# Input projections spread over all eight PSUM banks, with a double-buffered gate, an interleaved high/low split, softplus from |z|, and later layernorm steps

A Trainium2 kernel in raw Bass, reviewed for correctness before it was run.

## The reference

~~~python
import math
import jax, jax.numpy as jnp
from jax import lax
import numpy as np
D_MODEL = 1024
BATCH = 1
SEQ = 512
DEPTH = 1
DEC_BATCH = 1
DEC_SEQ = 32
PAST_LEN = 1024
CHUNK = 64
N_META = 16
CONV_CH = 512
CONV_WIDTH = 31
SB_HEADS = 8
SB_HEAD_DIM = 64
SB_WIDTH = SB_HEADS * SB_HEAD_DIM
MIX_WIDTH = CONV_CH + SB_WIDTH
IN_WIDTH = 2 * CONV_CH + 3 * SB_WIDTH
Q_BLOCK = 128
N_GROUPS = 4
EXPERTS_PER_GROUP = 8
N_EXPERTS = N_GROUPS * EXPERTS_PER_GROUP
TOP_K = 2
D_EXPERT = 256
EPS = 1e-6
kernel_name = 'hymba_conformer_stickbreak_hmoe_stream'
def rmsnorm(x, g):
    xf = x.astype(jnp.float32)
    y = xf * lax.rsqrt(jnp.mean(xf * xf, axis=-1, keepdims=True) + EPS)
    return (y * g.astype(jnp.float32)).astype(x.dtype)
def layernorm(x, g, b):
    xf = x.astype(jnp.float32)
    mu = jnp.mean(xf, axis=-1, keepdims=True)
    var = jnp.mean(jnp.square(xf - mu), axis=-1, keepdims=True)
    y = (xf - mu) * lax.rsqrt(var + EPS)
    return (y * g.astype(jnp.float32) + b.astype(jnp.float32)).astype(x.dtype)
def causal_dwconv(u_hist, w, b):
    y = lax.conv_general_dilated(u_hist, w[:, None, :], window_strides=(1,), padding='VALID',
                                 dimension_numbers=('NWC', 'WIO', 'NWC'),
                                 feature_group_count=CONV_CH)
    return y + b
def sb_block(q, k, v, q_start):
    scale = 1.0 / math.sqrt(SB_HEAD_DIM)
    z = jnp.einsum('bqhd,bkhd->bhqk', q.astype(jnp.float32), k.astype(jnp.float32)) * scale
    t = q_start + jnp.arange(q.shape[1])
    s = jnp.arange(k.shape[1])
    vis = s[None, :] < t[:, None]
    log_keep = jnp.where(vis, jax.nn.log_sigmoid(-z), 0.0)
    later = lax.cumsum(log_keep, axis=3, reverse=True) - log_keep
    w = jnp.where(vis, jnp.exp(jax.nn.log_sigmoid(z) + later), 0.0)
    return jnp.einsum('bhqk,bkhd->bqhd', w, v.astype(jnp.float32))
def stick_breaking(q, k, v, q_start):
    tq = q.shape[1]
    outs = []
    for s0 in range(0, tq, Q_BLOCK):
        s1 = min(s0 + Q_BLOCK, tq)
        n_keys = q_start + s1
        outs.append(sb_block(q[:, s0:s1], k[:, :n_keys], v[:, :n_keys], q_start + s0))
    return jnp.concatenate(outs, axis=1)
def head_rmsnorm(o, g):
    y = o * lax.rsqrt(jnp.mean(o * o, axis=-1, keepdims=True) + EPS)
    b, t = o.shape[0], o.shape[1]
    return y.reshape(b, t, SB_WIDTH) * g.astype(jnp.float32)
def hier_moe(h, w_rg, b_rg, w_re, b_re, w_e_in, w_e_out):
    b, t, d = h.shape
    hf = h.reshape(b * t, d)
    lg = (hf @ w_rg).astype(jnp.float32) + b_rg.astype(jnp.float32)
    p_g = jax.nn.softmax(lg, axis=-1)
    g_sel = jnp.argmax(lg, axis=-1)
    p_g_sel = jnp.max(p_g, axis=-1, keepdims=True)
    le = ((hf @ w_re).astype(jnp.float32) + b_re.astype(jnp.float32)).reshape(-1, N_GROUPS, EXPERTS_PER_GROUP)
    le_sel = jnp.einsum('nge,ng->ne', le, jax.nn.one_hot(g_sel, N_GROUPS, dtype=jnp.float32))
    p_e = jax.nn.softmax(le_sel, axis=-1)
    top_p, top_i = lax.top_k(p_e, TOP_K)
    top_p = top_p / jnp.sum(top_p, axis=-1, keepdims=True)
    expert_id = g_sel[:, None] * EXPERTS_PER_GROUP + top_i
    gates = jnp.sum(jax.nn.one_hot(expert_id, N_EXPERTS, dtype=jnp.float32)
                    * (p_g_sel * top_p)[..., None], axis=1)
    out = jnp.zeros((b * t, d), jnp.float32)
    for e in range(N_EXPERTS):
        gu = hf @ w_e_in[e]
        act = jax.nn.silu(gu[:, :D_EXPERT]) * gu[:, D_EXPERT:]
        out = out + gates[:, e:e + 1] * (act @ w_e_out[e]).astype(jnp.float32)
    return out.astype(h.dtype).reshape(b, t, d)
def layer(x, conv_hist, k_past, v_past, p):
    (g_mix, w_in, conv_w, conv_b, ln_g, ln_b, g_sb, w_out,
     g_ffn, w_rg, b_rg, w_re, b_re, w_e_in, w_e_out) = p
    b, t, _ = x.shape
    h = rmsnorm(x, g_mix)
    proj = h @ w_in
    a_val, a_gate, q, k, v = jnp.split(
        proj, [CONV_CH, 2 * CONV_CH, 2 * CONV_CH + SB_WIDTH, 2 * CONV_CH + 2 * SB_WIDTH], axis=-1)
    u = a_val * jax.nn.sigmoid(a_gate)
    u_hist = jnp.concatenate([conv_hist, u], axis=1)
    a_out = jax.nn.silu(layernorm(causal_dwconv(u_hist, conv_w, conv_b), ln_g, ln_b))
    q = q.reshape(b, t, SB_HEADS, SB_HEAD_DIM)
    k = k.reshape(b, t, SB_HEADS, SB_HEAD_DIM)
    v = v.reshape(b, t, SB_HEADS, SB_HEAD_DIM)
    if k_past is None:
        k_all, v_all, q_start = k, v, 0
    else:
        k_all = jnp.concatenate([k_past, k], axis=1)
        v_all = jnp.concatenate([v_past, v], axis=1)
        q_start = k_past.shape[1]
    b_out = head_rmsnorm(stick_breaking(q, k_all, v_all, q_start), g_sb).astype(x.dtype)
    x = x + jnp.concatenate([a_out, b_out], axis=-1) @ w_out
    x = x + hier_moe(rmsnorm(x, g_ffn), w_rg, b_rg, w_re, b_re, w_e_in, w_e_out)
    return x, k, v, u_hist[:, -(CONV_WIDTH - 1):]
def setup_inputs(seed: int = 0) -> dict:
    key = jax.random.key(seed)
    ks = jax.random.split(key, 24)
    f32 = jnp.float32
    nrm = lambda k, shape, s: jax.random.normal(k, shape, f32) * s
    return {
        'x_prompt': nrm(ks[0], (BATCH, SEQ, D_MODEL), 1.0),
        'x_sample': nrm(ks[1], (DEC_BATCH, DEC_SEQ, D_MODEL), 1.0),
        'cache_k': nrm(ks[2], (DEPTH, DEC_BATCH, PAST_LEN, SB_HEADS, SB_HEAD_DIM), 1.0),
        'cache_v': nrm(ks[3], (DEPTH, DEC_BATCH, PAST_LEN, SB_HEADS, SB_HEAD_DIM), 1.0),
        'cache_conv': nrm(ks[4], (DEPTH, DEC_BATCH, CONV_WIDTH - 1, CONV_CH), 0.5),
        'meta_tokens': nrm(ks[5], (N_META, D_MODEL), 1.0),
        'g_mix': 1.0 + nrm(ks[6], (DEPTH, D_MODEL), 0.02),
        'w_in': nrm(ks[7], (DEPTH, D_MODEL, IN_WIDTH), D_MODEL ** -0.5),
        'conv_w': nrm(ks[8], (DEPTH, CONV_WIDTH, CONV_CH), CONV_WIDTH ** -0.5),
        'conv_b': nrm(ks[9], (DEPTH, CONV_CH), 0.02),
        'conv_ln_g': 1.0 + nrm(ks[10], (DEPTH, CONV_CH), 0.02),
        'conv_ln_b': nrm(ks[11], (DEPTH, CONV_CH), 0.02),
        'g_sb': 1.0 + nrm(ks[12], (DEPTH, SB_WIDTH), 0.02),
        'w_out': nrm(ks[13], (DEPTH, MIX_WIDTH, D_MODEL), MIX_WIDTH ** -0.5),
        'g_ffn': 1.0 + nrm(ks[14], (DEPTH, D_MODEL), 0.02),
        'w_router_group': nrm(ks[15], (DEPTH, D_MODEL, N_GROUPS), D_MODEL ** -0.5),
        'b_router_group': nrm(ks[16], (DEPTH, N_GROUPS), 0.01),
        'w_router_expert': nrm(ks[17], (DEPTH, D_MODEL, N_EXPERTS), D_MODEL ** -0.5),
        'b_router_expert': nrm(ks[18], (DEPTH, N_EXPERTS), 0.01),
        'w_expert_in': nrm(ks[19], (DEPTH, N_EXPERTS, D_MODEL, 2 * D_EXPERT), D_MODEL ** -0.5),
        'w_expert_out': nrm(ks[20], (DEPTH, N_EXPERTS, D_EXPERT, D_MODEL), D_EXPERT ** -0.5),
        'g_final': 1.0 + nrm(ks[21], (D_MODEL,), 0.02),
    }
def reference(x_prompt, x_sample, cache_k, cache_v, cache_conv, meta_tokens,
              g_mix, w_in, conv_w, conv_b, conv_ln_g, conv_ln_b, g_sb, w_out,
              g_ffn, w_router_group, b_router_group, w_router_expert, b_router_expert,
              w_expert_in, w_expert_out, g_final):
    meta = jnp.broadcast_to(meta_tokens[None].astype(x_prompt.dtype), (x_prompt.shape[0], N_META, D_MODEL))
    xp = jnp.concatenate([meta, x_prompt], axis=1)
    xs = x_sample
    kp_l, vp_l, cp_l, ks_l, vs_l, cs_l = [], [], [], [], [], []
    for l in range(DEPTH):
        p = (g_mix[l], w_in[l], conv_w[l], conv_b[l], conv_ln_g[l], conv_ln_b[l], g_sb[l], w_out[l],
             g_ffn[l], w_router_group[l], b_router_group[l], w_router_expert[l], b_router_expert[l],
             w_expert_in[l], w_expert_out[l])
        zero_hist = jnp.zeros((xp.shape[0], CONV_WIDTH - 1, CONV_CH), xp.dtype)
        xp, kp, vp, cp = layer(xp, zero_hist, None, None, p)
        xs, ksn, vsn, csn = layer(xs, cache_conv[l], cache_k[l], cache_v[l], p)
        kp_l.append(kp); vp_l.append(vp); cp_l.append(cp)
        ks_l.append(ksn); vs_l.append(vsn); cs_l.append(csn)
    y_prompt = rmsnorm(xp, g_final)[:, N_META:]
    y_sample = rmsnorm(xs, g_final)
    new_k_prompt = jnp.stack(kp_l)
    new_v_prompt = jnp.stack(vp_l)
    new_conv_prompt = jnp.stack(cp_l)
    new_k_sample = jnp.stack(ks_l)
    new_v_sample = jnp.stack(vs_l)
    new_conv_sample = jnp.stack(cs_l)
    return (y_prompt, y_sample, new_k_prompt, new_v_prompt, new_conv_prompt,
            new_k_sample, new_v_sample, new_conv_sample)
_drawn_inputs = setup_inputs
def setup_inputs(seed=0):
    import zlib
    import numpy as np
    out = dict(_drawn_inputs(seed))
    spreads = {}
    factors = {'conv_ln_b': 3.663,
     'g_ffn': 2.726,
     'b_router_group': 8.0,
     'b_router_expert': 4.091,
     'g_final': 2.749}
    for name, (base, spread) in spreads.items():
        noise = np.random.default_rng([zlib.crc32(name.encode()), seed]).standard_normal(out[name].shape)
        drawn = base * np.exp(spread * noise) if base else spread * noise
        out[name] = __import__('jax').numpy.asarray(drawn.astype(out[name].dtype))
    for name, factor in factors.items():
        out[name] = (out[name] * factor).astype(out[name].dtype)
    return out
~~~

## The kernel before

This version passed the check below.

Parts that the change does not touch are left out, as marked.

~~~python
from contextlib import ExitStack
import concourse.bass as bass
from concourse import mybir
ALU = mybir.AluOpType
ACT = mybir.ActivationFunctionType
AX = mybir.AxisListType
F32 = mybir.dt.float32
F32R = mybir.dt.float32r
BF16 = mybir.dt.bfloat16
I32 = mybir.dt.int32
U32 = mybir.dt.uint32
P = 128
D = 1024
KD = D // P
CC = 512
NI = CC // P
HEADS, HD = 8, 64
META, SEQ, TS, PAST = 16, 512, 32, 1024
TP = META + SEQ
S0 = TP + 16
COLS = S0 + TS
HALF = COLS // 2
ROWS = [P, P, P, P, COLS - 4 * P]
NC = len(ROWS)
TAPS = 31
HIST = TAPS - 1
UW = HIST + TP + HIST + TS
US = HIST + TP
EPS = 1e-6
NEG = -1.0e30
ZCLAMP = 30.0
NG, EPG, NE, FE = 4, 8, 32, 256
TILE = 64
NTILE = COLS // TILE
BIGF = 65536.0
PAIRS = NE // 2
RING = 3
TAPS_EARLY = (13, 13, 13, 50)
TAPS_STEP = 2
LN_STEP = 24
LAG = 5
POOL_ADDS = ()
POOL_NORMS = ()
WSLOTS = 6
WARM = 12
HSLOTS = 3
MORE_TURNED, MORE_XT, MORE_GU, MORE_SIL, MORE_ACT, MORE_ACT_TURNED, MORE_ACT_T, MORE_ROWS, MORE_SCALED = range(1, 10)
MORE = MORE_SCALED
def build(nc, x_prompt, x_sample, cache_k, cache_v, cache_conv, meta, g_mix, w_in, conv_w, conv_b,
          ln_g, ln_b, g_sb, w_out, g_ffn, w_rg, b_rg, w_re, b_re, w_ei, w_eo, g_fin,
          y_p, y_s, nk_p, nv_p, ncv_p, nk_s, nv_s, ncv_s):
    with ExitStack() as ctx:
        def sb(name, shape, dt=F32):
            return ctx.enter_context(nc.sbuf_tensor(name, shape, dt))
        def sem(name):
            return ctx.enter_context(nc.semaphore(name))
        ps = ctx.enter_context(nc.psum_tensor("ps", [P, 8, 512], F32))
        x = sb("x", [P, NC, D])
        def sb_rounded(name, cols):
            with nc.sbuf_tensor(name, [P, cols], F32R) as t:
# ... lines 61 to 100 left out
        conv = part(14336, 4 * (UW - HIST)).rearrange("p (i t) -> p i t", i=NI)
        yc = part(16704, NI * COLS).rearrange("p (i t) -> p i t", i=NI)
        ot = part(19008, NC * CC).rearrange("p (c n) -> p c n", c=NC)
        ht_hi = cw_r[:, 0:4608].rearrange("p (k t) -> p k t", k=KD)
        w_hi = [cw_r[:, 4608 + 1024 * s:5632 + 1024 * s].rearrange("p (k n) -> p k n", k=KD) for s in range(HSLOTS)]
        ht_lo = low_r[:, :].rearrange("p (k t) -> p k t", k=KD)
        w_lo = [big_r[:, 1024 * s:1024 * s + 1024].rearrange("p (k n) -> p k n", k=KD) for s in range(WSLOTS)]
        h1 = [part(21568 + 1024 * b, 1024) for b in range(2)]
        qpair = part(21568, 2 * NI * 64).rearrange("p (a i t) -> p a i t", a=2, i=NI)
        sgm = part(23616, COLS)
        vecrow = part(24192, P)
        lnsq = part(0, NI * COLS).rearrange("p (i t) -> p i t", i=NI)
        lnv = part(12288, COLS)
        lnt = part(12864, COLS)
        lnr = part(13440, COLS)
        convrow = part(10240, CC)
        histrow = part(10752, CC)
        sq1 = part(14336, D)
        za = [part(3072 + 512 * b, 512) for b in range(3)]
# ... lines 120 to 139 left out
        GU_BANK = (2, 3, 7)
# ... lines 141 to 185 left out
        h2_dram = nc.dram_tensor("h2_dram", (COLS, D), F32, kind="Internal").ap()
        tab_dram = nc.dram_tensor("tab_dram", (COLS * NE, 4), F32, kind="Internal").ap()
        y_dram = nc.dram_tensor("y_dram", (2 * COLS, D), F32, kind="Internal").ap()
# ... lines 189 to 224 left out
        devsq_ready = sem("devsq_ready")
        var_done = sem("var_done")
        norm_ready = sem("norm_ready")
        ck_turned = sem("ck_turned")
        ckt_ready = sem("ckt_ready")
        v_done = sem("v_done")
        v_ready = sem("v_ready")
        qpair_ready = sem("qpair_ready")
        z_ready = sem("z_ready")
        zc_ready = sem("zc_ready")
        e_done = sem("e_done")
        l_done = sem("l_done")
        el_ready = sem("el_ready")
        cs_ready = sem("cs_ready")
        zr_ready = sem("zr_ready")
        w_ready = sem("w_ready")
        av_done = sem("av_done")
        o_ready = sem("o_ready")
        onorm_ready = sem("onorm_ready")
# ... lines 244 to 311 left out
        ROOTS_BEFORE = NC + 2 + NC
        N_CONST = 16
        EARLY_CONST = 9
# ... lines 315 to 334 left out
        NS = len(steps)
        for s, st in enumerate(steps):
            st["s"] = s
        ended = {}
        for st in steps:
            if st["last"]:
                ended[st["unit"]] = len(ended) + 1
        sums = [sum(not st["last"] for st in steps[:s + 1]) for s in range(NS)]
        unit_bank = lambda unit: 6 + unit if unit < 2 else 4 + unit % 2
        block = ctx.enter_context(nc.Block())
        def pair_loop(eng, step, tail=0):
            for g in range(RING):
                step(g, g, 0)
            rounds = (PAIRS - tail) // RING
            with eng.Fori(1, rounds) as n:
                for s in range(RING):
                    step(n * RING + s, s, n)
            for g in range(rounds * RING, PAIRS):
                step(g, g % RING, g // RING)
        def peeled(g):
            return isinstance(g, int)
        def by_partition(t, k):
            return t.rearrange("p (q k) -> p k q", k=k)
        def each_further_tile(eng, tile, before=lambda: None):
            eng.wait_ge(ent_ready, 1)
            most = eng.value_load(cnt[0:1, NE:NE + 1], min_val=0, max_val=COLS)
# ... lines 361 to 372 left out
        def _(sp):
# ... lines 374 to 393 left out
            sp.dma_start(convrow[0:TAPS, :], conv_w[0]).then_inc(convw_loaded, 16)
            sp.dma_start(histrow[0:HIST, :], cache_conv[0, 0]).then_inc(hist_loaded, 16)
            starts = []
            for i in range(NI):
# ... lines 398 to 400 left out
            for j, lo in enumerate(starts):
                if j >= WSLOTS:
                    sp.wait_ge(proj_done, j - WSLOTS + 1)
                sp.dma_start(win[j % WSLOTS], w3[:, :, lo:lo + P]).then_inc(win_loaded[j % WSLOTS], 16)
                if j == WSLOTS:
                    sp.wait_ge(small_ready, 3)
                    sp.dma_start(ckraw, cache_k[0, 0].rearrange("(b p) h d -> p b (h d)", p=P)).then_inc(ck_loaded, 16)
            sp.wait_ge(proj_done, 16)
            sp.dma_start(cv, cache_v[0, 0].rearrange("(b p) h d -> p b (h d)", p=P)).then_inc(cv_loaded, 16)
            for c in range(4):
                sp.wait_ge(v_ready, c + 1)
                sp.dma_start(nv_p[0, 0, P * c:P * c + P].rearrange("t h d -> t (h d)"), v[:, c, :]).then_inc(small_stored, 16)
            sp.wait_ge(v_ready, NC + 1)
            sp.dma_start(nv_p[0, 0, 512:TP].rearrange("t h d -> t (h d)"), v[0:16, 4, :]).then_inc(small_stored, 16)
            sp.dma_start(nv_s[0, 0].rearrange("t h d -> t (h d)"), v[32:64, 4, :]).then_inc(small_stored, 16)
            sp.wait_ge(av_done, few[8]["s"] + 1)
            sp.dma_start(wout, w_out[0].rearrange("(k p) n -> p k n", p=P)).then_inc(wout_loaded, 16)
            for c in range(NC):
# ... lines 419 to 422 left out
                else:
                    sp.dma_start(nk_p[0, 0, 512:TP].rearrange("t h d -> t (h d)"), src[0:16, :]).then_inc(ko_stored[c % 2], 16)
                    sp.dma_start(nk_s[0, 0].rearrange("t h d -> t (h d)"), src[32:64, :]).then_inc(ko_stored[c % 2], 16)
            sp.wait_ge(co_ready, 2)
            sp.dma_start(ncv_p[0, 0], co[0][0:HIST, :]).then_inc(small_stored, 16)
            sp.dma_start(ncv_s[0, 0], co[1][0:HIST, :]).then_inc(small_stored, 16)
            sp.wait_ge(mixa_ready, NI)
            sp.wait_ge(mixb_ready, NC)
# ... lines 431 to 437 left out
            sp.dma_start(bias36[:, NG:], b_re[0:1].broadcast_to([P, NE])).then_inc(router_loaded, 16)
            def load_wi(g, s, half):
                q = 2 * s + half
                if not peeled(g) or g >= RING:
# ... lines 442 to 516 left out
        def _(pool):
# ... lines 518 to 572 left out
            for s, st in enumerate(steps):
# ... lines 574 to 602 left out
                elif st["first"]:
                    pool.memset(new[:, 0:n], 0.0).then_inc(pool_chain, 1)
                    pool.wait_ge(el_ready, s + 1)
                    pool.wait_ge(pool_chain, st["unit"] + 1)
                    pool.tensor_copy(new[r0:r1, 0:n], el[s % 3][r0:r1, 0:n]).then_inc(cs_ready, 1)
                else:
                    pool.wait_ge(el_ready, s + 1)
                    pool.wait_ge(cs_ready, sums[st["before"]["s"]])
                    pool.tensor_tensor(new[:, 0:n], old[:, 0:n], el[s % 3][:, 0:n], ALU.add).then_inc(cs_ready, 1)
            root(stat_o[:, 0:4 * HEADS])
            root(stat_o[0:64, 4 * HEADS:5 * HEADS])
            pool.wait_ge(res_done, 1)
            def iota(out, pattern, base=0, by_partition=0):
                pool.iota(out, pattern, base=base, channel_multiplier=by_partition,
                          allow_small_or_imprecise_dtypes=True).then_inc(zero_ready, 1)
            iota(io32, [[1, NE]])
            iota(colid, [[P, NC]], by_partition=1)
# ... lines 620 to 636 left out
            def gather(g, s):
# ... lines 638 to 642 left out
                pool.indirect_dma_start(
                    out=xg[s], out_offset=None, in_=h2_dram,
                    in_offset=bass.IndirectOffsetOnAxis(ap=idx[s].bitcast(U32), axis=0),
                    bounds_check=COLS - 1, oob_is_err=False).then_inc(gathered[s], 16)
            def gates(g, s):
                if not peeled(g) or g >= RING:
# ... lines 649 to 652 left out
            def scatter(g, s, n):
# ... lines 654 to 659 left out
                pool.indirect_dma_start(
                    out=y_dram, out_offset=bass.IndirectOffsetOnAxis(ap=oidx[s].bitcast(U32), axis=0),
                    in_=yg[s], in_offset=None, bounds_check=2 * COLS - 1,
                    oob_is_err=False).then_inc(scattered[s], 16)
            def step(g, s, n):
                gather(g, s)
# ... lines 666 to 686 left out
            def more(n, e, t):
# ... lines 688 to 693 left out
                pool.indirect_dma_start(
                    out=xg[0][0:TILE], out_offset=None, in_=h2_dram,
                    in_offset=bass.IndirectOffsetOnAxis(ap=idx[0][0:TILE].bitcast(U32), axis=0),
                    bounds_check=COLS - 1, oob_is_err=False).then_inc(more_gathered, 16)
                pool.wait_ge(more_chain, n * MORE + MORE_SCALED)
                pool.sem_inc(pool_passed, 1)
                pool.indirect_dma_start(
                    out=y_dram, out_offset=bass.IndirectOffsetOnAxis(ap=oidx[0][0:TILE].bitcast(U32), axis=0),
                    in_=yg[0][0:TILE], in_offset=None, bounds_check=2 * COLS - 1,
                    oob_is_err=False).then_inc(more_scattered, 16)
                pool.wait_ge(more_scattered, n * 16 + 16)
                pool.sem_inc(more_free, 1)
            def table():
# ... lines 707 to 710 left out
                for k in range(2):
                    for c in range(NC):
                        w = ROWS[c]
                        pool.indirect_dma_start(
                            out=tab_dram, out_offset=bass.IndirectOffsetOnAxis(ap=adr[k][0:w, c:c + 1].bitcast(U32), axis=0),
                            in_=ent[k][0:w, c, :], in_offset=None, bounds_check=COLS * NE - 1,
                            oob_is_err=False).then_inc(tab_stored, 16)
                pool.wait_ge(tab_stored, 16 * 2 * NC)
                pool.sem_inc(more_free, 1)
# ... lines 720 to 736 left out
        def _(pe):
            pe.wait_ge(const_ready, N_CONST)
            pe.wait_ge(vec_loaded, 16 * 5)
            pe.transpose(ps[:, 7, 0:24], vecrow[0:24, :], ident[0:24, 0:24]).then_inc(small_turned, 1)
            def turn_input(c):
                w = ROWS[c]
                pe.wait_ge(h_ready, c + 1)
                if c >= 2:
                    pe.wait_ge(ht_ready, c - 1)
                pt = ps[:, 2 * (c % 2):2 * (c % 2) + 2, :].rearrange("p b (k t) -> p (b k) t", t=P)
                for k in range(KD):
                    mm = pe.transpose(pt[:, k, 0:w], h1[c % 2][0:w, P * k:P * k + P], ident[0:w, 0:w])
                mm.then_inc(h_turned, 1)
            def values(c):
                if c >= 2:
                    pe.wait_ge(v_ready, c - 1 if c < 4 else c)
                w = ROWS[c]
                pe.wait_ge(ht_ready, c + 1)
                for k in range(KD):
                    if c == 0 and k % 2 == 0:
# ... lines 757 to 761 left out
                    for n in range(2):
                        mm = pe.matmul(ps[w * n:w * n + w, 4 + n, 0:CC // 2], ht[:, k, P * c:P * c + w],
                                       wv[:, k, CC // 2 * n:CC // 2 * n + CC // 2], start=k == 0, stop=k == KD - 1,
                                       skip_group_check=True)
                mm.then_inc(v_done, 1)
            turn_input(0)
            turn_input(1)
            for c in range(2, NC):
                values(c - 2)
                turn_input(c)
            pe.wait_ge(small_ready, 1)
            pe.wait_ge(convw_loaded, 16)
            for i in range(NI):
                mm = pe.transpose(ps[:, 7, 31 * i:31 * i + 31], convrow[0:TAPS, P * i:P * i + P], ident[0:TAPS, 0:TAPS])
            mm.then_inc(small_turned, 1)
            pe.wait_ge(hist_loaded, 16)
            for i in range(NI):
                mm = pe.transpose(ps[:, 6, 30 * i:30 * i + 30], histrow[0:HIST, P * i:P * i + P], ident[0:HIST, 0:HIST])
            mm.then_inc(small_turned, 1)
            values(3)
            values(4)
            pe.wait_ge(ht_hi_ready, NC)
            pe.wait_ge(ht_lo_ready, NC)
            for j in range(16):
                pe.wait_ge(w_hi_ready, j + 1)
                pe.wait_ge(w_lo_ready, j + 1)
                if 2 <= j < 10 and j % 2 == 0:
                    pe.wait_ge(sig_done, (j - 2) // 2 + 1)
                elif 2 <= j < 10:
                    pe.wait_ge(u_done, (j - 3) // 2 + 1)
                elif j >= 10:
                    pe.wait_ge(qk_done, j - 9)
                for half in range(2):
                    cols = slice(HALF * half, HALF * half + HALF)
                    for k in range(KD):
                        for m, (w, h) in enumerate(((w_hi[j % HSLOTS], ht_hi), (w_hi[j % HSLOTS], ht_lo), (w_lo[j % WSLOTS], ht_hi))):
                            mm = pe.matmul(ps[:, 2 * (j % 2) + half, 0:HALF], w[:, k, :],
                                           h[:, k, cols], start=k == 0 and m == 0,
                                           stop=k == KD - 1 and m == 2)
                mm.then_inc(proj_done, 1)
            pe.wait_ge(ck_loaded, 16)
            for b in range(8):
                if b >= 2:
                    pe.wait_ge(ckt_ready, b - 1)
                elif b == 0:
                    pe.wait_ge(small_ready, 3)
                for i in range(NI):
                    mm = pe.transpose(ps[:, 6 + b % 2, P * i:P * i + P], ckraw[:, b, P * i:P * i + P], ident[:, :])
                mm.then_inc(ck_turned, 1)
            pe.wait_ge(qk_done, 8)
            def scores(s):
                st, z = steps[s], ps[:, s % 4, :]
                if s >= 4:
                    pe.wait_ge(w_ready, s - 3)
                if "h" in st:
                    i, r, b = st["h"] // 2, 64 * (st["h"] % 2), st["b"]
                    pe.matmul(z[:, 0:st["n"]], kt[r:r + 64, i, P * b:P * b + P], qt[r:r + 64, i, P * b:512],
                              start=True, stop=True)
                    pe.matmul(z[:, 0:P], identb[:, :], negb[:, :], start=False, stop=True,
                              skip_group_check=True).then_inc(z_ready, 1)
                    return
                q0, n, (r0, r1) = st["q0"], st["n"], st["rows"]
# ... lines 824 to 832 left out
                if st["own"]:
                    mm = pe.matmul(z[r0:r1, 0:n], identb[r0:r1, r0:r1],
                                   negb[r0:r1, r0:r1].unsqueeze(1).broadcast_to([r1 - r0, HEADS, 32]),
                                   start=False, stop=True, skip_group_check=True)
                mm.then_inc(z_ready, 1)
            def reduce_later(s):
                st, z = steps[s], ps[:, s % 4, :]
                (r0, r1), n = st["rows"], st["n"]
                pe.wait_ge(el_ready, s + 1)
                if not st["first"]:
                    pe.wait_ge(cs_ready, sums[st["before"]["s"]])
# ... lines 844 to 850 left out
                pe.matmul(z[r0:r1, 0:n], ntri[r0:r1, r0:r1], el[s % 3][r0:r1, 0:n], start=False, stop=True,
                          skip_group_check=True).then_inc(zr_ready, 1)
            def weigh(s):
                st = steps[s]
# ... lines 855 to 879 left out
            def mean():
                pe.wait_ge(o_ready, max(ended[0], ended[1]))
                pe.wait_ge(ln_summed, NI - 1)
                for half in range(2):
# ... lines 884 to 886 left out
            def variance():
# ... lines 888 to 891 left out
                mm.then_inc(var_done, 1)
            pe.wait_ge(ckt_ready, 8)
            pe.wait_ge(v_ready, NC + 1)
            pe.wait_ge(qpair_ready, 1 + 2 * NI)
            for s in range(NS + 3):
                if s < NS:
                    scores(s)
                if s == LN_STEP:
                    mean()
                if s == LN_STEP + 9:
                    variance()
                if 2 <= s < NS + 2:
                    reduce_later(s - 2)
                if s >= 3:
                    weigh(s - 3)
            pe.wait_ge(lnv_ready, 1)
            for c in range(NC):
                if c >= 2:
                    pe.wait_ge(ko_ready, c - 1)
                w = ROWS[c]
                for i in range(NI):
                    mm = pe.transpose(ps[0:w, 6 + c % 2, P * i:P * i + P], kt[:, i, P * c:P * c + w], ident[:, :])
                mm.then_inc(ko_turned, 1)
            pe.wait_ge(w_ready, NS)
            for b, lo in enumerate((US - HIST, US + TS)):
                for i in range(NI):
# ... lines 918 to 1058 left out
            def gate_up(g, s, n):
                for half in range(2):
                    pe.wait_ge(wi_loaded[2 * s + half], n * 16 + 16)
                pe.wait_ge(xt_ready, g + 1)
                if peeled(g) and g == 2:
# ... lines 1064 to 1079 left out
            def down(g, s, n):
                for half in range(2):
                    pe.wait_ge(wo_loaded[2 * s + half], n * 16 + 16)
                pe.wait_ge(act_t_ready, g + 1)
                if not peeled(g) or g >= 1:
# ... lines 1085 to 1131 left out
        def _(act):
# ... lines 1133 to 1140 left out
            def copy_v(c):
                w = ROWS[c]
                act.wait_ge(v_done, c + 1)
                if w == P:
                    act.copy(v[0:w, c, :], ps[0:w, 4 + c % 2, :]).then_inc(v_ready, 1)
                    return
                for n in range(2):
                    act.copy(v[0:w, c, CC // 2 * n:CC // 2 * n + CC // 2], ps[w * n:w * n + w, 4 + n, 0:CC // 2]).then_inc(v_ready, 1)
            act.wait_ge(small_turned, 1)
            act.copy(vt[:, :], ps[:, 7, 0:24]).then_inc(small_ready, 1)
            for c in range(NC):
                sumsq_input(c)
            for c in range(3):
                copy_v(c)
            act.wait_ge(small_turned, 2)
            act.copy(cwt[:, :, :], ps[:, 7, 0:NI * TAPS].rearrange("p (i j) -> p i j", i=NI)).then_inc(small_ready, 1)
            act.wait_ge(small_turned, 3)
            act.copy(u[:, :, US:US + HIST], ps[:, 6, 0:NI * HIST].rearrange("p (i j) -> p i j", i=NI)).then_inc(small_ready, 1)
            def upper(j):
                act.wait_ge(win_loaded[j % WSLOTS], 16 * (j // WSLOTS + 1))
                if j >= HSLOTS:
                    act.wait_ge(proj_done, j - HSLOTS + 1)
                act.copy(w_hi[j % HSLOTS], win[j % WSLOTS]).then_inc(w_hi_ready, 1)
            for j in range(HSLOTS):
                upper(j)
            for c in range(3, NC):
                copy_v(c)
            for i in range(NI):
                act.wait_ge(proj_done, 2 * i + 1)
                if i >= 1:
                    act.wait_ge(u_done, i)
                act.activation(sgm.rearrange("p (a t) -> p a t", a=2), ps[:, 0:2, 0:HALF], ACT.Sigmoid).then_inc(sig_done, 1)
                upper(2 * i + HSLOTS)
                upper(2 * i + HSLOTS + 1)
            for i in range(NI):
                act.wait_ge(proj_done, 9 + 2 * i)
                act.activation(kt[:, i, :].rearrange("p (a t) -> p a t", a=2), ps[:, 0:2, 0:HALF], ACT.Copy).then_inc(qk_done, 1)
                if 8 + 2 * i + HSLOTS < 16:
                    upper(8 + 2 * i + HSLOTS)
                act.wait_ge(proj_done, 10 + 2 * i)
                act.activation(qt[:, i, :].rearrange("p (a t) -> p a t", a=2), ps[:, 2:4, 0:HALF], ACT.Copy,
                               scale=HD ** -0.5).then_inc(qk_done, 1)
                if 9 + 2 * i + HSLOTS < 16:
                    upper(9 + 2 * i + HSLOTS)
            for b in range(8):
                act.wait_ge(ck_turned, b + 1)
                act.copy(ckt[:, :, P * b:P * b + P], ps[:, 6 + b % 2, :].rearrange("p (i t) -> p i t", i=NI)).then_inc(ckt_ready, 1)
            act.preload_act_table_set("natural_log_exp_and_others")
            def weights(s):
                st = steps[s]
                (r0, r1), n = st["rows"], st["n"]
                act.wait_ge(zr_ready, s + 1)
                if s >= 3:
                    act.wait_ge(av_done, s - 2)
                act.activation(wt[s % 3][r0:r1, 0:n], ps[r0:r1, s % 4, 0:n], ACT.Exp).then_inc(w_ready, 1)
            for s in range(NS + 2):
                if s < NS:
                    st = steps[s]
                    (r0, r1), n = st["rows"], st["n"]
                    a = za[s % 3][r0:r1, 0:n]
                    act.wait_ge(zc_ready, s + 1)
                    act.activation(a, a, ACT.Exp).then_inc(e_done, 1)
                i = s - LN_STEP - 2
                if 0 <= i < NI:
                    act.wait_ge(dev_ready, i + 1)
                    act.square(lnsq[:, i, :], yc[:, i, :]).then_inc(devsq_ready, 1)
                if s == LN_STEP + 11:
                    act.wait_ge(lnv_ready, 1)
                    act.activation(lnr, lnv, ACT.Ln).then_inc(lnl_done, 1)
                    act.wait_ge(lnl_done, 1)
                    act.activation(lnr, lnr, ACT.Exp, scale=-0.5).then_inc(lnr_done, 1)
                if s >= 2:
                    weights(s - 2)
                if s < NS:
                    act.wait_ge(e_done, s + 1)
                    act.activation(a, a, ACT.Ln, bias=1.0).then_inc(l_done, 1)
            for i in range(NI):
                act.wait_ge(norm_ready, i + 1)
                act.activation(mixt[:, i, :], yc[:, i, :], ACT.Silu, bias=vt[:, 16 + i:17 + i],
                               scale=vt[:, 12 + i:13 + i]).then_inc(mixa_ready, 1)
            for c in range(NC):
                w = ROWS[c]
                act.wait_ge(ko_turned, c + 1)
                if c >= 2:
                    act.wait_ge(ko_stored[c % 2], 16 * (c // 2))
                act.copy(ko[c % 2][0:w, :], ps[0:w, 6 + c % 2, :]).then_inc(ko_ready, 1)
            for b in range(2):
                act.wait_ge(co_turned, b + 1)
                act.copy(co[b][0:HIST, :], ps[0:HIST, b, :]).then_inc(co_ready, 1)
            def copy_h2t(c):
                w = ROWS[c]
# ... lines 1232 to 1256 left out
            act.wait_ge(gsub_ready, 3)
            act.activation(gex, gex, ACT.Exp).then_inc(gexp_ready, 1)
            act.activation(sm[:, 15:20], sm[:, 15:20], ACT.Exp).then_inc(gexp_ready, 1)
            act.activation(ex, ex, ACT.Exp).then_inc(eexp_ready, 1)
            def silu(g, s):
                act.wait_ge(gu_done, g + 1)
# ... lines 1263 to 1266 left out
            def gated_rows(g, s, n):
# ... lines 1268 to 1271 left out
                act.activation(yg[s].rearrange("p (m n) -> p m n", m=2), ps[:, 4:6, :],
                               ACT.Copy, scale=gat[s]).then_inc(yg_ready, 1)
            def step(g, s, n):
                silu(g, s)
                gated_rows(g, s, n)
            pair_loop(act, step, tail=1)
            def more(n, e, t):
# ... lines 1279 to 1282 left out
                act.activation(yg[0][0:TILE].rearrange("p (m n) -> p m n", m=2), ps[0:TILE, 4:6, :], ACT.Copy,
                               scale=more_tab[:, 2:3]).then_inc(more_chain, 1)
            each_further_tile(act, more)
            for c in range(NC):
# ... lines 1287 to 1291 left out
                if c - 1 in POOL_NORMS:
                    act.wait_ge(rstd_ready, ROOTS_BEFORE + c)
                    act.activation(yo[c - 1], x[:, c - 1, :], ACT.Copy, scale=stat[:, 39 + c:40 + c]).then_inc(scaled, 1)
        @block.vector
        def _(dve):
# ... lines 1297 to 1300 left out
            def link(ins):
                chain[0] += 1
                ins.then_inc(dve_chain, 1)
                dve.wait_ge(dve_chain, chain[0])
            def rstd(dst, src, scale):
                dve.tensor_scalar(dst, src, scale, EPS, ALU.mult, ALU.add).then_inc(var_ready, 1)
                rooted[0] += 1
                dve.wait_ge(rstd_ready, rooted[0])
# ... lines 1309 to 1316 left out
            def copy_ht(c):
                w = ROWS[c]
                dve.wait_ge(h_turned, c + 1)
                pt = ps[:, 2 * (c % 2):2 * (c % 2) + 2, :].rearrange("p b (k t) -> p (b k) t", t=P)
                dve.tensor_tensor(ht[:, :, P * c:P * c + w], pt[:, :, 0:w],
                                  vt[:, 0:KD].unsqueeze(2).broadcast_to([P, KD, w]), ALU.mult).then_inc(ht_ready, 1)
            scale_input(0)
            scale_input(1)
            dve.wait_ge(small_ready, 1)
            for c in range(NC):
                copy_ht(c)
                if c + 2 < NC:
                    scale_input(c + 2)
            for c in range(NC):
                cols = slice(P * c, P * c + ROWS[c])
                dve.wait_ge(ht_ready, c + 1)
                dve.tensor_copy(ht_hi[:, :, cols], ht[:, :, cols]).then_inc(ht_hi_ready, 1)
            for c in range(NC):
                cols = slice(P * c, P * c + ROWS[c])
                dve.wait_ge(ht_hi_ready, c + 1)
                dve.wait_ge(v_done, c + 1)
                dve.tensor_tensor(ht_lo[:, :, cols], ht[:, :, cols], ht_hi[:, :, cols].bitcast(F32), ALU.subtract).then_inc(ht_lo_ready, 1)
            def tap(i, j):
                if j == 0:
                    link(dve.tensor_scalar(conv[:, i, :], u[:, i, 0:CW], cwt[:, i, 0:1], None, ALU.mult))
                else:
                    link(dve.scalar_tensor_tensor(conv[:, i, :], u[:, i, j:j + CW], cwt[:, i, j:j + 1],
                                                  conv[:, i, :], ALU.mult, ALU.add))
                if j == TAPS - 1:
                    for dst, src in ((yc[:, i, 0:TP], conv[:, i, 0:TP]), (yc[:, i, S0:COLS], conv[:, i, US:US + TS])):
                        dve.tensor_scalar(dst, src, vt[:, 8 + i:9 + i], None, ALU.add).then_inc(yc_ready, 1)
            CW = UW - HIST
            taps = [(i, j) for i in range(NI) for j in range(TAPS)]
            dve.wait_ge(small_ready, 3)
            for i in range(NI):
                dve.wait_ge(proj_done, 2 * i + 2)
                dve.wait_ge(sig_done, i + 1)
                dve.tensor_tensor(u[:, i, HIST:HIST + HALF], ps[:, 2, 0:HALF], sgm[:, 0:HALF], ALU.mult).then_inc(conv_done, 1)
                dve.tensor_tensor(u[:, i, HIST + HALF:HIST + TP], ps[:, 3, 0:TP - HALF], sgm[:, HALF:TP], ALU.mult).then_inc(conv_done, 1)
                dve.tensor_tensor(u[:, i, UW - TS:UW], ps[:, 3, S0 - HALF:HALF], sgm[:, S0:COLS], ALU.mult).then_inc(u_done, 1)
                dve.wait_ge(conv_done, 2 * i + 2)
                dve.wait_ge(u_done, i + 1)
                for _ in range(TAPS_EARLY[i]):
                    tap(*taps.pop(0))
            def deviation(i):
                if i == 0:
                    dve.wait_ge(mean_done, 1)
                    dve.wait_ge(yc_ready, 2 * NI)
                dve.scalar_tensor_tensor(halves(yc[:, i, :]), ps[:, 6:8, 0:HALF], 1.0 / CC,
                                         halves(yc[:, i, :]), ALU.mult, ALU.add).then_inc(dev_ready, 1)
            def variances():
                dve.wait_ge(var_done, 1)
                dve.tensor_scalar(halves(lnv), ps[:, 6:8, 0:HALF], -1.0 / CC, EPS, ALU.mult, ALU.add).then_inc(lnv_ready, 1)
            def refine(j):
                if j == 0:
# ... lines 1372 to 1374 left out
                elif j == 1:
                    link(dve.tensor_tensor(lnt, lnt, lnv, ALU.mult))
                elif j == 2:
                    link(dve.tensor_scalar(lnt, lnt, -0.5, 1.5, ALU.mult, ALU.add))
                else:
                    link(dve.tensor_tensor(lnr, lnr, lnt, ALU.mult))
                    dve.wait_ge(dev_ready, NI)
            def normed(i):
                dve.tensor_tensor(yc[:, i, :], yc[:, i, :], lnr, ALU.mult).then_inc(norm_ready, 1)
            def clamp(s):
                st = steps[s]
                (r0, r1), n = st["rows"], st["n"]
                dve.wait_ge(z_ready, s + 1)
                if s >= 3:
                    dve.wait_ge(el_ready, s - 2)
                dve.tensor_scalar(za[s % 3][r0:r1, 0:n], ps[r0:r1, s % 4, 0:n], ZCLAMP, None, ALU.min).then_inc(zc_ready, 1)
            def softplus(s):
                st = steps[s]
                (r0, r1), n = st["rows"], st["n"]
                dve.wait_ge(l_done, s + 1)
                if s >= 3:
                    dve.wait_ge(zr_ready, s - 2)
                    dve.wait_ge(cs_ready, sums[s - 3])
                dve.tensor_tensor(el[s % 3][r0:r1, 0:n], ps[r0:r1, s % 4, 0:n], za[s % 3][r0:r1, 0:n],
                                  ALU.max).then_inc(el_ready, 1)
            def unit_out(s):
                st = steps[s]
                if not st["last"]:
                    return
                dve.wait_ge(av_done, s + 1)
                o = ps[:, unit_bank(st["unit"]), :]
                if "h" in st:
                    h = st["h"]
                    dve.tensor_copy(ot[:, 0:4, 64 * h:64 * h + 64],
                                    o[:, 0:256].rearrange("p (t d) -> p t d", t=4)).then_inc(o_ready, 1)
                else:
                    p0 = st["p0"]
                    dve.tensor_copy(ot[p0:p0 + 32, 4, :], o[p0:p0 + 32, :]).then_inc(o_ready, 1)
            for s in range(NS + 4):
                if s < NS:
                    clamp(s)
                if 0 <= s - LN_STEP - 1 < NI:
                    deviation(s - LN_STEP - 1)
                if s == LN_STEP + 10:
                    variances()
                if 0 <= s - LN_STEP - 12 < 4:
                    refine(s - LN_STEP - 12)
                if 0 <= s - LN_STEP - 16 < NI:
                    normed(s - LN_STEP - 16)
                if 1 <= s <= NS:
# ... lines 1425 to 1455 left out
            def residual(c):
# ... lines 1457 to 1461 left out
                else:
                    for n in range(2):
                        cols = slice(512 * n, 512 * n + 512)
                        dve.tensor_tensor(x[0:w, c, cols], x[0:w, c, cols], ps[w * n:w * n + w, 4 + n, :], ALU.add).then_inc(x2_ready, 1)
            def normed_h2(c):
                w = ROWS[c]
# ... lines 1468 to 1486 left out
                dve.wait_ge(rstd_ready, rooted[0])
                dve.tensor_scalar(h, h, stat[0:w, 32 + c:33 + c], None, ALU.mult).then_inc(h2_ready, 1)
            def choose(c):
                w = ROWS[c]
# ... lines 1491 to 1562 left out
            places(4)
            dve.tensor_tensor(c3(gex), lg[:, :, 0:NG], wide(gmax, NG), ALU.subtract).then_inc(gsub_ready, 1)
            m1, m2 = top8[:, :, 0], top8[:, :, 1]
            gsum, esum, t0, e2, pg, p1, p2 = (sm[:, 5 * k:5 * k + 5] for k in range(7))
            g12 = sm[:, 40:40 + 2 * NC].rearrange("p (c k) -> p c k", c=NC)
            dve.tensor_tensor(e2, m2, m1, ALU.subtract).then_inc(gsub_ready, 1)
            dve.tensor_tensor(c3(ex), lg[:, :, NG:NG + NE], m1.unsqueeze(2).broadcast_to([P, NC, NE]), ALU.subtract).then_inc(gsub_ready, 1)
            dve.wait_ge(tab_summed, 1)
            sums2 = ps[:, 6, 0:2 * PAIRS].rearrange("p (f g) -> p g f", f=2)
            dve.tensor_scalar(tab[:, :, 0:2], sums2, BIGF, None, ALU.add).then_inc(tab_ready, 1)
            dve.wait_ge(gexp_ready, 2)
            link(dve.tensor_reduce(gsum, c3(gex), AX.X, ALU.add))
# ... lines 1575 to 1671 left out
_INS = ['x_prompt', 'x_sample', 'cache_k', 'cache_v', 'cache_conv', 'meta_tokens', 'g_mix', 'w_in',
        'conv_w', 'conv_b', 'conv_ln_g', 'conv_ln_b', 'g_sb', 'w_out', 'g_ffn', 'w_router_group',
        'b_router_group', 'w_router_expert', 'b_router_expert', 'w_expert_in', 'w_expert_out', 'g_final']
_OUTS = [(1, SEQ, D), (1, TS, D), (1, 1, TP, HEADS, HD), (1, 1, TP, HEADS, HD), (1, 1, HIST, CC),
         (1, 1, TS, HEADS, HD), (1, 1, TS, HEADS, HD), (1, 1, HIST, CC)]
def kernel(**inputs):
# ... lines 1678 to 1683 left out
    for name in _INS:
        a = _np.ascontiguousarray(inputs[name])
        arrays[f"in_{name}"] = a
        args.append(nc.dram_tensor(f"in_{name}", a.shape, _mybir.dt.from_np(a.dtype), kind="ExternalInput").ap())
    for i, shape in enumerate(_OUTS):
        args.append(nc.dram_tensor(f"out_{i}", shape, _mybir.dt.float32, kind="ExternalOutput").ap())
# ... lines 1690 to 1693 left out
~~~

## The change

The projections move from four PSUM banks to all eight, so as far as the banks go the tensor engine can run four products ahead of the scalar and vector engines. The sigmoid buffer is doubled to match. The high and low parts of the normalised input are made chunk by chunk as the transposes land, and the first product is reordered to start before the low parts exist. In attention, softplus becomes max(z, 0) + ln(1 + exp(-|z|)), which moves the first pass over the scores from the vector engine to the scalar engine. Fewer convolution taps run early, layernorm moves four steps later, and ten spare matmuls keep the tensor engine busy at the start of attention.

~~~diff
--- before.py
+++ after.py
@@ -27,23 +27,23 @@
 UW = HIST + TP + HIST + TS
 US = HIST + TP
 EPS = 1e-6
 NEG = -1.0e30
-ZCLAMP = 30.0
 NG, EPG, NE, FE = 4, 8, 32, 256
 TILE = 64
 NTILE = COLS // TILE
 BIGF = 65536.0
 PAIRS = NE // 2
 RING = 3
-TAPS_EARLY = (13, 13, 13, 50)
+TAPS_EARLY = (13, 13, 13, 42)
 TAPS_STEP = 2
-LN_STEP = 24
+LN_STEP = 28
 LAG = 5
 POOL_ADDS = ()
 POOL_NORMS = ()
 WSLOTS = 6
 WARM = 12
+SPARE = 10
 HSLOTS = 3
 MORE_TURNED, MORE_XT, MORE_GU, MORE_SIL, MORE_ACT, MORE_ACT_TURNED, MORE_ACT_T, MORE_ROWS, MORE_SCALED = range(1, 10)
 MORE = MORE_SCALED
 def build(nc, x_prompt, x_sample, cache_k, cache_v, cache_conv, meta, g_mix, w_in, conv_w, conv_b,
@@ -106,9 +106,9 @@
         ht_lo = low_r[:, :].rearrange("p (k t) -> p k t", k=KD)
         w_lo = [big_r[:, 1024 * s:1024 * s + 1024].rearrange("p (k n) -> p k n", k=KD) for s in range(WSLOTS)]
         h1 = [part(21568 + 1024 * b, 1024) for b in range(2)]
         qpair = part(21568, 2 * NI * 64).rearrange("p (a i t) -> p a i t", a=2, i=NI)
-        sgm = part(23616, COLS)
+        sgm = [part(23616, COLS), part(6144, COLS)]
         vecrow = part(24192, P)
         lnsq = part(0, NI * COLS).rearrange("p (i t) -> p i t", i=NI)
         lnv = part(12288, COLS)
         lnt = part(12864, COLS)
@@ -230,9 +230,9 @@
         v_done = sem("v_done")
         v_ready = sem("v_ready")
         qpair_ready = sem("qpair_ready")
         z_ready = sem("z_ready")
-        zc_ready = sem("zc_ready")
+        zabs_ready = sem("zabs_ready")
         e_done = sem("e_done")
         l_done = sem("l_done")
         el_ready = sem("el_ready")
         cs_ready = sem("cs_ready")
@@ -340,8 +340,9 @@
             if st["last"]:
                 ended[st["unit"]] = len(ended) + 1
         sums = [sum(not st["last"] for st in steps[:s + 1]) for s in range(NS)]
         unit_bank = lambda unit: 6 + unit if unit < 2 else 4 + unit % 2
+        proj_bank = lambda j: 2 * (j % 4)
         block = ctx.enter_context(nc.Block())
         def pair_loop(eng, step, tail=0):
             for g in range(RING):
                 step(g, g, 0)
@@ -779,35 +780,52 @@
                 mm = pe.transpose(ps[:, 6, 30 * i:30 * i + 30], histrow[0:HIST, P * i:P * i + P], ident[0:HIST, 0:HIST])
             mm.then_inc(small_turned, 1)
             values(3)
             values(4)
+            def product(j, half, k, w, h, first, last):
+                cols = slice(HALF * half, HALF * half + HALF)
+                return pe.matmul(ps[:, proj_bank(j) + half, 0:HALF], w[:, k, :], h[:, k, cols], start=first, stop=last,
+                                 skip_group_check=True)
             pe.wait_ge(ht_hi_ready, NC)
-            pe.wait_ge(ht_lo_ready, NC)
-            for j in range(16):
+            pe.wait_ge(w_hi_ready, 1)
+            for half in range(2):
+                for k in range(KD):
+                    product(0, half, k, w_hi[0], ht_hi, k == 0, False)
+            pe.wait_ge(w_lo_ready, 1)
+            for half in range(2):
+                for k in range(KD):
+                    product(0, half, k, w_lo[0], ht_hi, False, False)
+            for half in range(2):
+                pe.wait_ge(ht_lo_ready, NC if half else 3)
+                for k in range(KD):
+                    mm = product(0, half, k, w_hi[0], ht_lo, False, k == KD - 1)
+            mm.then_inc(proj_done, 1)
+            for j in range(1, 16):
                 pe.wait_ge(w_hi_ready, j + 1)
                 pe.wait_ge(w_lo_ready, j + 1)
-                if 2 <= j < 10 and j % 2 == 0:
-                    pe.wait_ge(sig_done, (j - 2) // 2 + 1)
-                elif 2 <= j < 10:
-                    pe.wait_ge(u_done, (j - 3) // 2 + 1)
-                elif j >= 10:
-                    pe.wait_ge(qk_done, j - 9)
+                if j == 2:
+                    pe.wait_ge(v_ready, NC + 1)
+                elif j == 3:
+                    pe.wait_ge(small_ready, 3)
+                elif 4 <= j < 12 and j % 2 == 0:
+                    pe.wait_ge(sig_done, (j - 4) // 2 + 1)
+                elif 4 <= j < 12:
+                    pe.wait_ge(u_done, (j - 5) // 2 + 1)
+                elif j >= 12:
+                    pe.wait_ge(qk_done, j - 11)
                 for half in range(2):
-                    cols = slice(HALF * half, HALF * half + HALF)
                     for k in range(KD):
                         for m, (w, h) in enumerate(((w_hi[j % HSLOTS], ht_hi), (w_hi[j % HSLOTS], ht_lo), (w_lo[j % WSLOTS], ht_hi))):
-                            mm = pe.matmul(ps[:, 2 * (j % 2) + half, 0:HALF], w[:, k, :],
-                                           h[:, k, cols], start=k == 0 and m == 0,
-                                           stop=k == KD - 1 and m == 2)
+                            mm = product(j, half, k, w, h, k == 0 and m == 0, k == KD - 1 and m == 2)
                 mm.then_inc(proj_done, 1)
             pe.wait_ge(ck_loaded, 16)
             for b in range(8):
-                if b >= 2:
-                    pe.wait_ge(ckt_ready, b - 1)
-                elif b == 0:
-                    pe.wait_ge(small_ready, 3)
+                if b >= 4:
+                    pe.wait_ge(ckt_ready, b - 3)
+                elif b % 2 == 0:
+                    pe.wait_ge(qk_done, 5 + b // 2)
                 for i in range(NI):
-                    mm = pe.transpose(ps[:, 6 + b % 2, P * i:P * i + P], ckraw[:, b, P * i:P * i + P], ident[:, :])
+                    mm = pe.transpose(ps[:, b % 4, P * i:P * i + P], ckraw[:, b, P * i:P * i + P], ident[:, :])
                 mm.then_inc(ck_turned, 1)
             pe.wait_ge(qk_done, 8)
             def scores(s):
                 st, z = steps[s], ps[:, s % 4, :]
@@ -899,8 +917,11 @@
                 if s == LN_STEP:
                     mean()
                 if s == LN_STEP + 9:
                     variance()
+                if s == 2:
+                    for _ in range(SPARE):
+                        pe.matmul(ps[:, 5, 0:P], ident[:, :], ident[:, :], start=True, stop=True, skip_group_check=True)
                 if 2 <= s < NS + 2:
                     reduce_later(s - 2)
                 if s >= 3:
                     weigh(s - 3)
@@ -1164,28 +1185,30 @@
             for j in range(HSLOTS):
                 upper(j)
             for c in range(3, NC):
                 copy_v(c)
+            def banks(j):
+                return ps[:, proj_bank(j):proj_bank(j) + 2, 0:HALF]
             for i in range(NI):
                 act.wait_ge(proj_done, 2 * i + 1)
-                if i >= 1:
-                    act.wait_ge(u_done, i)
-                act.activation(sgm.rearrange("p (a t) -> p a t", a=2), ps[:, 0:2, 0:HALF], ACT.Sigmoid).then_inc(sig_done, 1)
+                if i >= 2:
+                    act.wait_ge(u_done, i - 1)
+                act.activation(sgm[i % 2].rearrange("p (a t) -> p a t", a=2), banks(2 * i), ACT.Sigmoid).then_inc(sig_done, 1)
                 upper(2 * i + HSLOTS)
                 upper(2 * i + HSLOTS + 1)
             for i in range(NI):
                 act.wait_ge(proj_done, 9 + 2 * i)
-                act.activation(kt[:, i, :].rearrange("p (a t) -> p a t", a=2), ps[:, 0:2, 0:HALF], ACT.Copy).then_inc(qk_done, 1)
+                act.activation(kt[:, i, :].rearrange("p (a t) -> p a t", a=2), banks(8 + 2 * i), ACT.Copy).then_inc(qk_done, 1)
                 if 8 + 2 * i + HSLOTS < 16:
                     upper(8 + 2 * i + HSLOTS)
                 act.wait_ge(proj_done, 10 + 2 * i)
-                act.activation(qt[:, i, :].rearrange("p (a t) -> p a t", a=2), ps[:, 2:4, 0:HALF], ACT.Copy,
+                act.activation(qt[:, i, :].rearrange("p (a t) -> p a t", a=2), banks(9 + 2 * i), ACT.Copy,
                                scale=HD ** -0.5).then_inc(qk_done, 1)
                 if 9 + 2 * i + HSLOTS < 16:
                     upper(9 + 2 * i + HSLOTS)
             for b in range(8):
                 act.wait_ge(ck_turned, b + 1)
-                act.copy(ckt[:, :, P * b:P * b + P], ps[:, 6 + b % 2, :].rearrange("p (i t) -> p i t", i=NI)).then_inc(ckt_ready, 1)
+                act.copy(ckt[:, :, P * b:P * b + P], ps[:, b % 4, :].rearrange("p (i t) -> p i t", i=NI)).then_inc(ckt_ready, 1)
             act.preload_act_table_set("natural_log_exp_and_others")
             def weights(s):
                 st = steps[s]
                 (r0, r1), n = st["rows"], st["n"]
@@ -1197,10 +1220,14 @@
                 if s < NS:
                     st = steps[s]
                     (r0, r1), n = st["rows"], st["n"]
                     a = za[s % 3][r0:r1, 0:n]
-                    act.wait_ge(zc_ready, s + 1)
-                    act.activation(a, a, ACT.Exp).then_inc(e_done, 1)
+                    act.wait_ge(z_ready, s + 1)
+                    if s >= 3:
+                        act.wait_ge(el_ready, s - 2)
+                    act.activation(a, ps[r0:r1, s % 4, 0:n], ACT.Abs).then_inc(zabs_ready, 1)
+                    act.wait_ge(zabs_ready, s + 1)
+                    act.activation(a, a, ACT.Exp, scale=-1.0).then_inc(e_done, 1)
                 i = s - LN_STEP - 2
                 if 0 <= i < NI:
                     act.wait_ge(dev_ready, i + 1)
                     act.square(lnsq[:, i, :], yc[:, i, :]).then_inc(devsq_ready, 1)
@@ -1322,21 +1349,26 @@
                                   vt[:, 0:KD].unsqueeze(2).broadcast_to([P, KD, w]), ALU.mult).then_inc(ht_ready, 1)
             scale_input(0)
             scale_input(1)
             dve.wait_ge(small_ready, 1)
+            def high_part(c):
+                cols = slice(P * c, P * c + ROWS[c])
+                dve.wait_ge(ht_ready, c + 1)
+                dve.tensor_copy(ht_hi[:, :, cols], ht[:, :, cols]).then_inc(ht_hi_ready, 1)
+            def low_part(c):
+                cols = slice(P * c, P * c + ROWS[c])
+                dve.wait_ge(ht_hi_ready, c + 1)
+                dve.wait_ge(v_done, c + 1)
+                dve.tensor_tensor(ht_lo[:, :, cols], ht[:, :, cols], ht_hi[:, :, cols].bitcast(F32), ALU.subtract).then_inc(ht_lo_ready, 1)
             for c in range(NC):
                 copy_ht(c)
                 if c + 2 < NC:
                     scale_input(c + 2)
-            for c in range(NC):
-                cols = slice(P * c, P * c + ROWS[c])
-                dve.wait_ge(ht_ready, c + 1)
-                dve.tensor_copy(ht_hi[:, :, cols], ht[:, :, cols]).then_inc(ht_hi_ready, 1)
-            for c in range(NC):
-                cols = slice(P * c, P * c + ROWS[c])
-                dve.wait_ge(ht_hi_ready, c + 1)
-                dve.wait_ge(v_done, c + 1)
-                dve.tensor_tensor(ht_lo[:, :, cols], ht[:, :, cols], ht_hi[:, :, cols].bitcast(F32), ALU.subtract).then_inc(ht_lo_ready, 1)
+                high_part(c)
+                if c >= 2:
+                    low_part(c - 2)
+            low_part(3)
+            low_part(4)
             def tap(i, j):
                 if j == 0:
                     link(dve.tensor_scalar(conv[:, i, :], u[:, i, 0:CW], cwt[:, i, 0:1], None, ALU.mult))
                 else:
@@ -1350,11 +1382,12 @@
             dve.wait_ge(small_ready, 3)
             for i in range(NI):
                 dve.wait_ge(proj_done, 2 * i + 2)
                 dve.wait_ge(sig_done, i + 1)
-                dve.tensor_tensor(u[:, i, HIST:HIST + HALF], ps[:, 2, 0:HALF], sgm[:, 0:HALF], ALU.mult).then_inc(conv_done, 1)
-                dve.tensor_tensor(u[:, i, HIST + HALF:HIST + TP], ps[:, 3, 0:TP - HALF], sgm[:, HALF:TP], ALU.mult).then_inc(conv_done, 1)
-                dve.tensor_tensor(u[:, i, UW - TS:UW], ps[:, 3, S0 - HALF:HALF], sgm[:, S0:COLS], ALU.mult).then_inc(u_done, 1)
+                b, sg = proj_bank(2 * i + 1), sgm[i % 2]
+                dve.tensor_tensor(u[:, i, HIST:HIST + HALF], ps[:, b, 0:HALF], sg[:, 0:HALF], ALU.mult).then_inc(conv_done, 1)
+                dve.tensor_tensor(u[:, i, HIST + HALF:HIST + TP], ps[:, b + 1, 0:TP - HALF], sg[:, HALF:TP], ALU.mult).then_inc(conv_done, 1)
+                dve.tensor_tensor(u[:, i, UW - TS:UW], ps[:, b + 1, S0 - HALF:HALF], sg[:, S0:COLS], ALU.mult).then_inc(u_done, 1)
                 dve.wait_ge(conv_done, 2 * i + 2)
                 dve.wait_ge(u_done, i + 1)
                 for _ in range(TAPS_EARLY[i]):
                     tap(*taps.pop(0))
@@ -1380,24 +1413,17 @@
                     link(dve.tensor_tensor(lnr, lnr, lnt, ALU.mult))
                     dve.wait_ge(dev_ready, NI)
             def normed(i):
                 dve.tensor_tensor(yc[:, i, :], yc[:, i, :], lnr, ALU.mult).then_inc(norm_ready, 1)
-            def clamp(s):
-                st = steps[s]
-                (r0, r1), n = st["rows"], st["n"]
-                dve.wait_ge(z_ready, s + 1)
-                if s >= 3:
-                    dve.wait_ge(el_ready, s - 2)
-                dve.tensor_scalar(za[s % 3][r0:r1, 0:n], ps[r0:r1, s % 4, 0:n], ZCLAMP, None, ALU.min).then_inc(zc_ready, 1)
             def softplus(s):
                 st = steps[s]
                 (r0, r1), n = st["rows"], st["n"]
                 dve.wait_ge(l_done, s + 1)
                 if s >= 3:
                     dve.wait_ge(zr_ready, s - 2)
                     dve.wait_ge(cs_ready, sums[s - 3])
-                dve.tensor_tensor(el[s % 3][r0:r1, 0:n], ps[r0:r1, s % 4, 0:n], za[s % 3][r0:r1, 0:n],
-                                  ALU.max).then_inc(el_ready, 1)
+                dve.scalar_tensor_tensor(el[s % 3][r0:r1, 0:n], ps[r0:r1, s % 4, 0:n], 0.0, za[s % 3][r0:r1, 0:n],
+                                         ALU.max, ALU.add).then_inc(el_ready, 1)
             def unit_out(s):
                 st = steps[s]
                 if not st["last"]:
                     return
@@ -1410,10 +1436,8 @@
                 else:
                     p0 = st["p0"]
                     dve.tensor_copy(ot[p0:p0 + 32, 4, :], o[p0:p0 + 32, :]).then_inc(o_ready, 1)
             for s in range(NS + 4):
-                if s < NS:
-                    clamp(s)
                 if 0 <= s - LN_STEP - 1 < NI:
                     deviation(s - LN_STEP - 1)
                 if s == LN_STEP + 10:
                     variances()
~~~

## The check

The check is the build for the chip, then a run in the instruction-level simulator with its race detector on. The run must end, and the outputs must be finite and agree with the reference within bounds. The ways it can end:

A. it passes
B. a data race: two accesses to the same memory (SBUF, PSUM or DRAM) that nothing orders, a PSUM bank conflict among them
C. a semaphore race: a wait that different increments can meet, or an increment or clear that is not ordered with a wait and can change what the wait sees
D. deadlock or hang: instructions wait on each other for ever, whether the build finds the cycle, the simulator stops, or the run times out
E. NaN or inf turns up in an output or on the way
F. wrong values: finite, but they differ from the reference by more than the check allows
G. a read of memory that was never written or still holds another tile's data, or an access out of bounds
H. the build refuses the kernel: no space, an operand or instruction that the hardware rules do not allow, or a check of the builder such as low-precision accumulation
I. the chip stops the program with an error

## The review, before the run

**PSUM banks in the projections.** `proj_bank` gives banks 0, 2, 4, 6 for j%4 = 0..3, each with its neighbour.
- j=0 and j=1 take banks 0-3 from `turn_input`. `pe.wait_ge(ht_hi_ready, NC)` follows `copy_ht(4)` in vector order, so those banks have been read.
- j=2 takes banks 4 and 5 from `values`. It waits `v_ready` 6, which is four single increments plus two for chunk 4.
- j=3 takes banks 6 and 7 from the small transposes and waits `small_ready` 3.
- j=4,6,8,10 wait `sig_done` 1..4, and j=5,7,9,11 wait `u_done` 1..4. Each is the reader of product j-4.
- j=12..15 wait `qk_done` 1..4, the readers of products 8..11.
- The readers use the same function: `banks(2 * i)`, `proj_bank(2 * i + 1)`, `banks(8 + 2 * i)`, `banks(9 + 2 * i)`.

**Cached-key transposes** use banks 0-3. b=0,1 need the readers of product 12 (`qk_done` 5), and b=2,3 those of product 13 (`qk_done` 6). b>=4 waits `ckt_ready` b-3. The scores then wait `qk_done` 8 and `ckt_ready` 8.

**First product.** The two halves lie in separate banks, and each has one start, at k=0 of the first pass. By the Trainium skill's PSUM page, a start clears bits only in its own bank, so interleaving the halves is sound. Half 0 covers columns 0..287, which is chunks 0-2, and waits `ht_lo_ready` 3. Half 1 waits 5.

**High/low split.** `low_part(c)` keeps its `v_done` c+1 wait, needed if `ht_lo` is written over `ht`. Inside the loop it handles chunk c-2, and `values(c-2)` precedes `turn_input(c)`, which `copy_ht(c)` already needed. `low_part(3)` and `low_part(4)` need `values(3)` and `values(4)`, which depend on scalar copies and not on these parts. There is no cycle.

**Projection progress.** `upper(2i+4)` waits `proj_done` 2i+2. For i=2 this is product 5, which needs only `u_done` 1. `upper(15)` waits `proj_done` 13, and product 12 needs `qk_done` 1. All counts are reachable.

**Gate buffers.** `sgm[i % 2]` is rewritten at i=2 after `u_done` 1 and at i=3 after `u_done` 2, the correct readers.

**Least trusted place:** `part(6144, COLS)`, columns 6144..6719. Window slots end at 6144 and `convrow` starts at 10240. The 4096 columns between fit the value weights, which are dead by `proj_done` 3. The `ckraw` load can be in flight then. Its `small_ready` wait suggests it covers `convrow` and `histrow` rather than 6144, but its definition is not shown. Pool work after the last `w_lo` follows `u_done` 4, because `upper(15)` waits `proj_done` 13.

**Softplus.** Abs waits `z_ready` s+1 and, for s>=3, `el_ready` s-2, so the reader of `za[s % 3]` three steps back has finished. Exp waits `zabs_ready` and Ln waits `e_done`. The vector read follows `l_done`. The reduction's write into the bank follows `el_ready`, so the new scalar read is ordered before it. A masked score of -1e30 gives exp 0, ln 1 = 0 and max 0. The operand order of `scalar_tensor_tensor` matches its use in `tap`. The skill's ScalarE page lists abs as filler in every table set.

**Step counts.** Eight heads of four blocks, plus apparently nine sample and five tail steps, give NS=46. Remaining taps are 124-81=43, or 22 steps at two each, before step 28. Variance falls at 37, the scalar root at 39, refine at 40-43 and the last `normed` at 47. The loops run to 48, 47 and 49 respectively. The relative offsets between engines are unchanged, and removing `clamp` only drops waits.

**Spare matmuls** write bank 5 at s=2. Product 14's reader is done by `qk_done` 8, and the first `weigh` comes at s=3.

Chances: A 0.79, B 0.08, C 0.01, D 0.04, E 0.01, F 0.03, G 0.01, H 0.02, I 0.01.

Forecast: A

## The result

The version passed the check. It also gave the right result on a Trainium2 chip.

## Why

The version passed the simulator run with the race detector on and gave the right result on a chip. The code shown accounts for most of why it holds. No run with a part left out is shown, so every slip named below was not run.

**Eight banks.** `proj_bank = lambda j: 2 * (j % 4)` makes product j reuse the banks of product j-4, and each wait names that product's reader.
- j=4, 6, 8, 10 wait `sig_done` 1 to 4.
- j=5, 7, 9, 11 wait `u_done` 1 to 4.
- j=12 to 15 wait `qk_done` 1 to 4.

The first trip has other predecessors. Product 2 enters banks 4 and 5 behind `pe.wait_ge(v_ready, NC + 1)`. That is 6: four increments for the full chunks and two for chunk 4. Waiting for `NC` would have left the last copy out of bank 5 unordered against the new product. Product 3 enters banks 6 and 7 behind `pe.wait_ge(small_ready, 3)`, which covers all three small copies.

**Readers moved with the writers.** The scalar engine uses `banks(2 * i)`, `banks(8 + 2 * i)` and `banks(9 + 2 * i)`. The vector engine uses `proj_bank(2 * i + 1)`. One reader left at its old fixed bank would have read the wrong banks on its odd trips.

**Cached keys.** The transposes now use banks 0 to 3. `pe.wait_ge(qk_done, 5 + b // 2)` gives 5 for b=0 and 6 for b=2, the readers of products 12 and 13. From b=4, `ckt_ready` b-3 names the copy four blocks back.

**The first product.** Its three passes share one start per half, `k == 0` in the first pass only. A second start would have lost the first pass's sums. `HALF` is 288, so half 0 reaches into chunk 2, and `pe.wait_ge(ht_lo_ready, NC if half else 3)` waits for three chunks. Waiting for two would have read columns 256 to 287 before anything ordered them.

**The two gate buffers.** `act.wait_ge(u_done, i - 1)` orders the rewrite at i=2 after the reader at i=0, and i=3 after i=1. The second buffer, `part(6144, COLS)`, may share memory with tensors whose definitions are not printed. The race-clean run and the right outputs show no conflict; the printed code alone does not settle it.

**Softplus.** `act.wait_ge(z_ready, s + 1)` orders Abs after the scores, and `el_ready` s-2 frees `za[s % 3]` from the vector read three steps back. The chain `zabs_ready`, `e_done`, `l_done`, `el_ready` puts both reads of the score bank before `reduce_later` adds into it. The formula max(z, 0) + ln(1 + exp(-|z|)) never takes the exponential of a positive number, so `ZCLAMP` could go. Without `scale=-1.0` a masked score of -1e30 would have overflowed.

**The layernorm window.** With `LN_STEP` 28, `normed(3)` falls at vector trip 47 and the loop covers trips below `NS + 4`, so `NS` must be at least 44. With fewer steps `norm_ready` would stop short of 4 and the scalar engine would wait for ever. `steps` is not printed; the finished run shows that the bound holds.

**Spare matmuls.** They write bank 5 at s=2, behind `pe.wait_ge(qk_done, 8)` and before the first `weigh`, on the same in-order engine.

**Not settled.** The evidence gives no measure of speed and no error margin. It does not show what else, if anything, lies in the first 4608 columns of `cw_r` now that `high_part` writes them earlier; the run shows only that nothing raced there and that the outputs were right.

## On a chip

The Trainium skill's page "PSUM — Partial Sum Buffer" says that a bank collision raises an error status rather than a stall, and that near the edge of the overlap a read can be wrong without the error. Here the chip gave the right result; how many runs it made is not shown, so this rests on that statement and on the waits in the code.

## The review in hindsight

The forecast was right. What decided it was following bank reuse product by product: each of the sixteen products was matched to the reader of product j-4 or to the earlier user of the bank, including the `v_ready` count of 6.

The trust placed lowest, in `part(6144, COLS)`, went to a sensible spot, because the layout there is only partly printed. The review said that its reading of `ckraw` was inference; it placed the value weights there from their size alone.

Two steps were thinner than they look. "removing `clamp` only drops waits" holds for the vector engine, but the scalar engine gained explicit waits on `z_ready` and `el_ready`. These replace a wait on `zc_ready` that implied both, so no new cycle arises; the review did not say so. "give NS=46" was inferred from shapes, since `steps` is not printed; the bound that matters, `NS` at least 44 for `normed(3)`, was not stated. The earlier write of `ht_hi` into `cw_r` was also not examined.

## What to carry to other kernels

When a bank rotation is widened, check two things: that each steady-state wait covers every reader of the product exactly one rotation back, and that the first trip waits for whatever used each bank before. Count increments that come in pairs, as the two copies of a split chunk do here. When a pass moves to another engine, list the waits that the removed instruction carried and find each one on the new engine. When work shifts to later trips of a loop, check that the last piece still falls inside every engine's trip count.
